# A change to a kernel

A Trainium2 kernel in raw Bass for eight cores. Each change is traced through the code before it is run; then its result is given, and at the end why.

## The inputs

From the reference program:

~~~python
D_MODEL = 1024
BATCH = 8
SEQ = 2048
DEPTH = 2
DEC_BATCH = 128
DEC_SEQ = 1
PAST_LEN = 16384
N_EVEN = (DEPTH + 1) // 2
N_ODD = DEPTH // 2
EPS = 1e-6
MEM_LEN = 256
X_HEADS = 4
X_HEAD_DIM = D_MODEL // X_HEADS
D_A = D_MODEL // 2
CONV_A_W = 31
D_B = D_MODEL // 2
POOL_WINDOWS = (2, 4, 8, 16)
MAX_POOL = 16
POOL_GROUP_DIM = D_B // len(POOL_WINDOWS)
D_C = D_MODEL // 2
C_HEADS = 4
C_HEAD_DIM = D_C // C_HEADS
CHUNK = 128
D_D = D_MODEL // 2
CONV_D_W = 3
D_FF = ((8 * D_MODEL + 3 * 256 - 1) // (3 * 256)) * 256
def setup_inputs(seed: int = 0) -> dict:
    key = jax.random.key(seed)
    ks = iter(jax.random.split(key, 40))
    f_in_even = 2 * D_A + D_B
    f_in_odd = 2 * D_C + 3 * D_D
    return {
        'x_prompt': _nrm(next(ks), (BATCH, SEQ, D_MODEL), 1.0),
        'x_sample': _nrm(next(ks), (DEC_BATCH, DEC_SEQ, D_MODEL), 1.0),
        'mem_prompt': _nrm(next(ks), (BATCH, MEM_LEN, D_MODEL), 1.0),
        'state_convA': _nrm(next(ks), (N_EVEN, DEC_BATCH, CONV_A_W - 1, D_A), 0.5),
        'state_poolB': _nrm(next(ks), (N_EVEN, DEC_BATCH, MAX_POOL - 1, D_B), 1.0),
        'state_convD': _nrm(next(ks), (N_ODD, DEC_BATCH, CONV_D_W - 1, D_D), 0.5),
        'cache_mem_k': _nrm(next(ks), (DEPTH, DEC_BATCH, MEM_LEN, X_HEADS, X_HEAD_DIM), 1.0),
        'cache_mem_v': _nrm(next(ks), (DEPTH, DEC_BATCH, MEM_LEN, X_HEADS, X_HEAD_DIM), 1.0),
        'norm_mix': 1.0 + _nrm(next(ks), (DEPTH, D_MODEL), 0.01),
        'norm_x': 1.0 + _nrm(next(ks), (DEPTH, D_MODEL), 0.01),
        'norm_ffn': 1.0 + _nrm(next(ks), (DEPTH, D_MODEL), 0.01),
        'norm_final': 1.0 + _nrm(next(ks), (D_MODEL,), 0.01),
        'w_in_even': _nrm(next(ks), (N_EVEN, D_MODEL, f_in_even), D_MODEL ** -0.5),
        'conv_a_w': _nrm(next(ks), (N_EVEN, CONV_A_W, D_A), CONV_A_W ** -0.5),
        'conv_a_b': _nrm(next(ks), (N_EVEN, D_A), 0.01),
        'ln_a_g': 1.0 + _nrm(next(ks), (N_EVEN, D_A), 0.01),
        'ln_a_b': _nrm(next(ks), (N_EVEN, D_A), 0.01),
        'pool_b_w': _nrm(next(ks), (N_EVEN, len(POOL_WINDOWS), POOL_GROUP_DIM, POOL_GROUP_DIM), POOL_GROUP_DIM ** -0.5),
        'pool_b_scale': 1.0 + _nrm(next(ks), (N_EVEN, D_B), 0.1),
        'w_out_even': _nrm(next(ks), (N_EVEN, D_A + D_B, D_MODEL), (D_A + D_B) ** -0.5),
        'w_in_odd': _nrm(next(ks), (N_ODD, D_MODEL, f_in_odd), D_MODEL ** -0.5),
        'ln_c_g': 1.0 + _nrm(next(ks), (N_ODD, D_C), 0.01),
        'ln_c_b': _nrm(next(ks), (N_ODD, D_C), 0.01),
        'ws_c': _nrm(next(ks), (N_ODD, C_HEADS, CHUNK, CHUNK), CHUNK ** -0.5),
        'bs_c': 1.0 + _nrm(next(ks), (N_ODD, C_HEADS, CHUNK), 0.01),
        'conv_d_w': _nrm(next(ks), (N_ODD, CONV_D_W, D_D), CONV_D_W ** -0.5),
        'w_out_odd': _nrm(next(ks), (N_ODD, D_C + D_D, D_MODEL), (D_C + D_D) ** -0.5),
        'wq_x': _nrm(next(ks), (DEPTH, D_MODEL, D_MODEL), D_MODEL ** -0.5),
        'wk_x': _nrm(next(ks), (DEPTH, D_MODEL, D_MODEL), D_MODEL ** -0.5),
        'wv_x': _nrm(next(ks), (DEPTH, D_MODEL, D_MODEL), D_MODEL ** -0.5),
        'wo_x': _nrm(next(ks), (DEPTH, D_MODEL, D_MODEL), D_MODEL ** -0.5),
        'w_gate': _nrm(next(ks), (DEPTH, D_MODEL, D_FF), D_MODEL ** -0.5),
        'w_up': _nrm(next(ks), (DEPTH, D_MODEL, D_FF), D_MODEL ** -0.5),
        'w_down': _nrm(next(ks), (DEPTH, D_FF, D_MODEL), D_FF ** -0.5),
    }
~~~

## The kernel

This version passes the check below. Parts that the changes do not touch are left out, as marked.

~~~python
import numpy as np
import concourse.bass as bass
import concourse.mybir as mybir
from concourse.bass_utils import run_bass_kernel_spmd
from contextlib import ExitStack
F32 = mybir.dt.float32
BF16 = mybir.dt.bfloat16
I32 = mybir.dt.int32
ALU = mybir.AluOpType
AF = mybir.ActivationFunctionType
AX = mybir.AxisListType
NCORE = 8
D = 1024
SEQ = 2048
NS = 16
DFF = 2816
EPS = 1e-6
S = "s"
PT4 = (0, 1, 2, 3)
# ... lines 20 to 23 left out
UNITS = [(g, f, n) for g, us in enumerate(FFN) for f, n in us]
LAST = len(UNITS) - 1
F_LAST = range(UNITS[LAST][1], UNITS[LAST][1] + UNITS[LAST][2])
# ... lines 27 to 30 left out
KVH = [(0, 0), (0, 1), (1, 0), (1, 1)]
# ... lines 32 to 50 left out
        self.before = {}
        self.after = {}
# ... lines 53 to 59 left out
    def tick(self, kind, key, by=1, frees=None):
        self.n[kind] += by
        self.value[kind, key] = self.n[kind]
        if frees is not None:
            self.after.setdefault(frees, {})[kind] = self.n[kind]
        return self.sem.get(kind), by
    def land(self, kind, key):
        return self.tick(kind, key, 16)
    def bank(self, key, hold=False):
        while self.turn % 8 in self.held:
            self.turn += 1
        b = self.turn % 8
        self.turn += 1
        if hold:
            self.held.add(b)
        self.bank_of[key] = b
        self.before[key] = self.last[b]
        self.last[b] = key
        return b
# ... lines 79 to 87 left out
    def wait_ge(self, kind, key):
        self.wait_value(kind, self.t.value[kind, key] if self.e.real else self.t.value.get((kind, key), 1))
# ... lines 90 to 93 left out
    def bank(self, key, hold=False):
        b = self.t.bank(key, hold)
        for kind, v in self.t.freed(key):
            self.wait_value(kind, v)
        return b
class Dry:
    real = False
    def then_inc(self, sem, by):
        return self
    def wait_ge(self, sem, v):
        return self
# ... lines 105 to 123 left out
def build_program():
# ... lines 125 to 146 left out
    with ExitStack() as es:
        T = Table()
        def sbt(name, shape, dt):
            return es.enter_context(nc.sbuf_tensor(name, list(shape), dt))
        xT = [sbt("xT%d" % t, [128, 8, 512], F32) for t in PT4]
        xS = sbt("xS", [128, 8, NS], F32)
# ... lines 153 to 156 left out
        ident_f = sbt("ident_f", [128, 128], F32)
# ... lines 158 to 162 left out
        eps_t = sbt("eps_t", [128, 1], F32)
# ... lines 164 to 188 left out
        smv = [sbt("smv%d" % i, [128, 16], F32) for i in range(2)]
        slots = sbt("slots", [128, 12288], F32)
        WW = 11640
        W = sbt("W", [128, WW], F32)
        pb = [es.enter_context(nc.psum_tensor("pb%d" % i, [128, 512], F32)) for i in range(8)]
# ... lines 194 to 209 left out
        def bk(key):
            return pb[T.bank_of[key]]
# ... lines 212 to 245 left out
        sta = ktw[0:120, 0:1024].rearrange("p (j f) -> p j f", f=256)
        wrep = vpw[0:120, 0:256]
# ... lines 248 to 289 left out
        gF = av(W, 30720, [128, D], F32)
        ys = [av(W, 35008, [128, D], F32), av(W, 39104, [128, D], F32), av(hA, 0, [128, D], F32), av(hA, 4096, [128, D], F32)]
        def hbuf(n, t):
            return hT[t] if n[:3] == "ffn" else hT[t % 2]
# ... lines 294 to 299 left out
        def x_ready(n, t):
            if n == "mix0":
                return "a_x", t
            o = {"x0": "m0", "ffn0": "a0", "x1": "m1", "ffn1": "a1"}.get(n)
            if o is not None:
                return "v_add", (o, t)
            return "v_add", ("d", 0, 3, t)
# ... lines 307 to 397 left out
        def sp_hist(p, hf):
            cols = slice(256 * hf, 256 * hf + 256)
# ... lines 400 to 409 left out
        def y_buf(t, s):
            return 0 if t == S else (1 + 4 * t + s) % 4
        def y_steps():
            return [(S, 0)] + [(t, s) for t in PT4 for s in range(4)]
# ... lines 414 to 488 left out
        def pool_kvw(p, h):
            i, hf = KVH[h]
# ... lines 491 to 682 left out
        def pe_x(p, t, blocks):
            e = p.e
            for s in blocks:
                i = xbuf(t, s)
                p.wait_ge(xsem(t, s), (t, s if t > 1 else 3))
                for kq in range(2):
                    b = p.bank(("x", t, s, kq))
                    for k4 in range(4):
                        kc = kq * 4 + k4
# ... lines 692 to 877 left out
        def pe_attn(p, l, mixer_out):
            e = p.e
            sample = pe_attn_sample(p, l)
# ... lines 881 to 892 left out
            def transposed(t, s):
                for i in range(2):
                    T.drop(("s", l, t, s, i))
                p.wait_ge("v_pn", (l, t, s))
                b = p.bank(("pt", l, t, s))
                for h in range(4):
                    for mc in range(2):
                        j = h * 2 + mc
                        i = e.transpose(out=bf(b)[:, j * 128:(j + 1) * 128], in_=Pn[s % 2][:, h, mc * 128:(mc + 1) * 128], identity=ident_b[:])
                i.then_inc(*T.tick("m_pt", (l, t, s)))
# ... lines 903 to 917 left out
            for t in PT4:
                scores(t, 0)
                scores(t, 1)
                if t == 0:
                    p.wait_ge("v_h", ("x%d" % l, S))
                    proj_sample(p, ("qs", l), [lambda kc, f0=f0: Wq[:, kc, f0:f0 + 128] for f0 in range(0, 1024, 128)]).then_inc(*T.tick("m_q", (l, S)))
# ... lines 924 to 928 left out
                next(sample, None)
                transposed(t, 1)
                scores(t, 3)
                filler(t, 2)
# ... lines 933 to 941 stand in the diff
                filler(t, 4)
                next(sample, None)
# ... lines 944 to 951 left out
                if 0 < t < 3:
                    pe_rms(p, "ffn%d" % l, t - 1)
                next(sample, None)
            pe_gu(p, l, 1, 1)
            next(sample, None)
# ... lines 957 to 965 stand in the diff
                pass
            pe_out_sample(p, "a%d" % l, Wo, oS)
            pe_down(p, l, 0, 0, (0, 4))
            pe_rms(p, "ffn%d" % l, S)
            pe_down(p, l, 0, 0, (4, 8))
# ... lines 971 to 1033 left out
        def pe_gu(p, l, f, t):
            u = unit_of(f)
            q = f - UNITS[u][1]
            p.wait_ge("d_gu%d" % (u % 2), (l, u, 1))
            p.wait_ge("v_h", ("ffn%d" % l, t))
            for j, kind in enumerate("gu"):
                proj(p, (kind, l, f, t), lambda kc: gu[u % 2][j][:, kc, q * 128:(q + 1) * 128], hT[t]).then_inc(*T.tick("m_" + kind, (l, f, t)))
# ... lines 1041 to 1045 left out
        def pe_down(p, l, g, t, part=(0, 8), half=None):
            n = g_len(g)
            p.wait_ge("d_dn%d" % (g % 2), (l, g))
            p.wait_ge("v_act", (l, g_first(g) + n - 1, t))
            if t == S:
                b = p.bank(("ds", l, g))
                for oc in range(8):
                    i = group(p, pb[b][:, oc * NS:(oc + 1) * NS], [(dn[g % 2][:, j, oc * 128:(oc + 1) * 128], actS[:, j, :]) for j in range(n)])
                i.then_inc(*T.tick("m_d", (l, g, S)))
                return
            for oc in range(*part):
                tk = slice(0, 512) if half is None else slice(256 * half, 256 * half + 256)
                b = p.bank(("d", l, g, t, oc, half))
                group(p, pb[b][:, tk], [(dn[g % 2][:, j, oc * 128:(oc + 1) * 128], act[:, j, t, tk]) for j in range(n)]).then_inc(*T.tick("m_d", (l, g, t, oc, half)))
                T.tick("m_d", (l, g, t, oc), 0)
        def pe_ffn(p, l):
            side = pe_side(p) if l == 0 else iter(())
            for u in range(2, len(UNITS)):
# ... lines 1064 to 1080 left out
                pe_down(p, l, g, S)
                pe_down(p, l, g, 1)
                pe_rms(p, "mix1", 0)
                pe_down(p, l, g, 2)
                pe_rms(p, "mix1", S)
                pe_rms(p, "mix1", 1)
                pe_down(p, l, g, 3)
# ... lines 1088 to 1116 stand in the diff
        def pe_v(p, t):
            h = hT[t % 2]
            p.wait_ge("v_h", ("mix1", t))
            for s in range(4):
                b = p.bank(("v", t, s))
                group(p, pb[b][:, :], [(h[:, kc, s * 128:(s + 1) * 128], WC[:, kc, 512:1024]) for kc in range(8)]).then_inc(*T.tick("m_v", (t, s)))
        def pe_u(p, t):
            for c in range(4):
                proj(p, ("u", "o", t, c), lambda kc: WC[:, kc, c * 128:(c + 1) * 128], hT[t % 2]).then_inc(*T.tick("m_oddu", (t, c)))
        def pe_chb(p, t):
            for c in range(4):
                p.wait_ge("d_od%d" % (c // 2), 2)
                for k, i in (("c", 1), ("h", 2), ("b", 0)):
                    proj(p, ("od", t, c, k), lambda kc: WD[c // 2][:, kc, i, (c % 2) * 128:(c % 2) * 128 + 128], hT[t % 2]).then_inc(*T.tick("m_odd", (t, c, k)))
        def pe_chb_sample(p):
            proj_sample(p, "chbs", [lambda kc, i=i, c=c: WD[c // 2][:, kc, i, (c % 2) * 128:(c % 2) * 128 + 128] for i in (1, 2, 0) for c in range(4)]).then_inc(
# ... lines 1133 to 1142 left out
        def act_prog(p):
# ... lines 1144 to 1158 left out
            act_rstd(p, "mix0", 0)
            p.wait_ge("m_x", S)
            e.activation(out=xS[:], in_=bk(("x", S))[:, 0:8 * NS].rearrange("p (a t) -> p a t", t=NS), func=AF.Copy).then_inc(*T.tick("a_x", S, frees=("x", S)))
            act_sq(p, "mix0", S)
# ... lines 1163 to 1173 stand in the diff
            act_in(p, 1)
            act_kv(p, 0)
            act_kv(p, 1)
            for t in (1, 2):
                act_x(p, t + 1, (0, 1))
                act_x(p, t + 1, (2, 3))
                act_sq(p, "mix0", t + 1)
# ... lines 1181 to 1202 left out
            for g in range(4):
                i = e.activation(out=yS[:, 4 + g, :], in_=bk("pools")[:, g * NS:(g + 1) * NS], func=AF.Identity, scale=prm[:, C_PBS + g:C_PBS + g + 1])
            i.then_inc(*T.tick("a_pooly", S, frees="pools"))
            act_q(p, 0, 0, 0, 3)
            act_sq(p, "x0", S)
            act_ln(p, 3)
# ... lines 1209 to 1214 stand in the diff
            act_uv_sample(p)
            act_v(p, 0)
# ... lines 1217 to 1233 left out
            act_sq(p, "x1", 1)
            act_rstd(p, "x1", 1)
# ... lines 1236 to 1238 left out
        def act_x(p, t, blocks):
            if t == 3:
# ... lines 1241 to 1257 stand in the diff
                    p.wait_ge("v_h", (p.norm_s, S))
                p.e.activation(out=hS[:], in_=xS[:], func=AF.Square).then_inc(*T.tick("a_sq", (n, S)))
                return
# ... lines 1261 to 1274 stand in the diff
            p.wait_ge("m_rms", (n, t))
            if t == S:
                p.norm_s = n
            elif rstd_of(n, t) is rstd2:
# ... lines 1279 to 1284 left out
            else:
                if p.norm is not None:
                    p.wait_ge("v_h", p.norm)
                p.norm = (n, t)
            p.e.activation(out=r, in_=b[:, 0:NS] if t == S else b[:, :], func=AF.Ln, bias=eps_t[:, 0:1], scale=1.0).then_inc(*T.tick("a_ln", (n, t), frees=("rms", n, t)))
            p.wait_ge("a_ln", (n, t))
            p.e.activation(out=r, in_=r, func=AF.Exp, scale=-0.5).then_inc(*T.tick("a_rstd", (n, t)))
        def act_kv(p, h):
            i, hf = KVH[h]
            for mc in range(2):
# ... lines 1295 to 1299 left out
                p.e.dma_start(out=(o_pk, o_pv)[i][0, mc * 128:(mc + 1) * 128, hf * 512:(hf + 1) * 512], in_=stg[mc]).then_inc(*T.land("d_stg%d" % mc, (h, mc)))
# ... lines 1301 to 1321 left out
        def act_in(p, t):
            e = p.e
            for c in range(4):
# ... lines 1325 to 1328 left out
                p.wait_ge("m_even", (t, c, "z"))
                p.wait_ge("v_zh", (t, "in"))
# ... lines 1331 to 1337 stand in the diff
            p.wait_ge("m_even", S)
            p.e.activation(out=aS[2][:], in_=b[:, 64:128].rearrange("p (c t) -> p c t", t=NS), func=AF.Sigmoid).then_inc(*T.tick("a_sig", S))
            p.e.activation(out=aS[0][:], in_=b[:, 128:192].rearrange("p (c t) -> p c t", t=NS), func=AF.Copy).then_inc(*T.tick("a_zb", S, frees="evs"))
        def act_conv(p, t):
            e = p.e
            for c in range(4):
# ... lines 1344 to 1347 left out
                bias = prm[:, C_AB + c:C_AB + c + 1]
                e.activation(out=ca[:, c, :], in_=b[:, :], func=AF.Identity, bias=bias, scale=1.0).then_inc(*T.tick("a_cab", (t, c, "f"), frees=("conv", t, c)))
                e.activation(out=yTe[:, c, :], in_=b[:, :], func=AF.Identity, bias=bias, scale=1.0).then_inc(*T.tick("a_cab", (t, c), frees=("conv", t, c)))
                e.activation(out=csq[:, c, :], in_=b[:, :], func=AF.Square, bias=bias, scale=1.0).then_inc(*T.tick("a_csq", (t, c), frees=("conv", t, c)))
        def act_pooly(p, t):
            for g in range(4):
                p.wait_ge("m_pool", (t, g))
                p.e.activation(out=yTe[:, 4 + g, :], in_=bk(("pool", t, g))[:, :], func=AF.Identity, scale=prm[:, C_PBS + g:C_PBS + g + 1]).then_inc(
                    *T.tick("a_pooly", (t, g), frees=("pool", t, g)))
        def act_ln(p, t):
# ... lines 1358 to 1362 left out
            e.activation(out=tmp1, in_=b[:, :], func=AF.Square).then_inc(*T.tick("a_lnt", (t, "m2")))
            e.activation(out=tmp2, in_=b[:, :], func=AF.Copy).then_inc(*T.tick("a_lnt", (t, "mu"), frees=("lnm", t)))
            p.wait_ge("v_lnt", t)
            e.activation(out=tmp1, in_=tmp1, func=AF.Ln, bias=eps_t[:, 0:1], scale=1.0).then_inc(*T.tick("a_lnt", (t, "ln")))
            p.wait_ge("a_lnt", (t, "ln"))
            e.activation(out=tmp1, in_=tmp1, func=AF.Exp, scale=-0.5).then_inc(*T.tick("a_lnt", (t, "rs")))
        def act_lny(p, t):
            for c in range(4):
                p.wait_ge("v_lny", (t, c))
                p.e.activation(out=yTe[:, c, :], in_=ca[:, c, :], func=AF.Silu, scale=prm[:, C_LAG + c:C_LAG + c + 1], bias=prm[:, C_LAB + c:C_LAB + c + 1]).then_inc(
                    *T.tick("a_lny", (t, c)))
# ... lines 1374 to 1390 left out
        def act_tok(p, key, stage, nrow, after=None):
# ... lines 1392 to 1395 left out
        def act_q(p, l, t, lo, hi):
            for fc in range(lo, hi):
                p.wait_ge("m_q", (l, t, fc))
                if l and t == 0 and fc == 0:
                    p.wait_ge("v_yg", (3, 3))
                p.e.activation(out=qT[:, fc, :], in_=bk(("q", l, t, fc))[:, :], func=AF.Identity, scale=0.0625).then_inc(*T.tick("a_q", (l, t, fc), frees=("q", l, t, fc)))
        def act_attn(p, l):
            e = p.e
            sample = act_attn_sample(p, l)
            def probs(t, s):
# ... lines 1406 to 1414 left out
                for h in range(4):
                    e.activation(out=Pun[r][:, h, :], in_=bk(("s", l, t, s, h // 2))[:, (h % 2) * 256:(h % 2) * 256 + 256], func=AF.Exp,
                                 bias=sm2[r][:, h:h + 1], scale=1.0, accum_out=sm2[r][:, 4 + h:5 + h]).then_inc(*T.tick("a_p", (l, t, s, h), frees=("s", l, t, s, h // 2)))
            def transposed(t, s):
                p.wait_ge("m_pt", (l, t, s))
                e.activation(out=PT[:, :, s * 128:(s + 1) * 128], in_=bf(T.bank_of["pt", l, t, s]).rearrange("p (a t) -> p a t", t=128), func=AF.Copy).then_inc(
                    *T.tick("a_pt", (l, t, s), frees=("pt", l, t, s)))
            def filler(t, part):
                if part >= 2:
                    if t < 3:
# ... lines 1425 to 1431 stand in the diff
                    p.wait_ge("m_q", (l, S))
                    e.activation(out=qS[:], in_=bk(("qs", l))[:, 0:8 * NS].rearrange("p (a t) -> p a t", t=NS), func=AF.Identity, scale=0.0625).then_inc(
                        *T.tick("a_q", (l, S), frees=("qs", l)))
                probs(t, 1)
# ... lines 1436 to 1459 stand in the diff
                if 0 < t < 3:
                    act_rstd(p, "ffn%d" % l, t - 1)
                next(sample, None)
            act_silu(p, l, 1, 1)
# ... lines 1464 to 1473 stand in the diff
                pass
            act_sq(p, "ffn%d" % l, S)
            act_rstd(p, "ffn%d" % l, S)
            for u in range(2):
                act_silu_sample(p, l, u)
        def act_attn_sample(p, l):
# ... lines 1480 to 1491 left out
            e.activation(out=S_sm, in_=bk(("ss", l))[:, 0:256], func=AF.Exp, bias=sms[:, 0:1], scale=1.0, accum_out=sms[:, 4:5]).then_inc(
# ... lines 1493 to 1506 left out
        def act_silu(p, l, f, t):
            if (f, t) == (0, 0):
                p.silus = 0
                p.before = []
            if len(p.before) >= 2:
                p.wait_ge("v_act", p.before[-2])
            p.wait_ge("m_g", (l, f, t))
            p.e.activation(out=silu_buf(p), in_=bk(("g", l, f, t))[:, :], func=AF.Silu).then_inc(*T.tick("a_silu", (l, f, t), frees=("g", l, f, t)))
            p.before.append((l, f, t))
# ... lines 1516 to 1521 left out
        def act_ffn(p, l):
            side = act_side(p) if l == 0 else iter(())
            for u in range(2, len(UNITS)):
# ... lines 1525 to 1534 left out
                if u % 2 == 0 or g < 3:
                    continue
                act_sq(p, "mix1", 0)
                act_rstd(p, "mix1", 0)
                act_sq(p, "mix1", S)
                act_sq(p, "mix1", 1)
                act_rstd(p, "mix1", S)
# ... lines 1542 to 1586 stand in the diff
            p.e.activation(out=aS[0][:], in_=b[:, 0:64].rearrange("p (c t) -> p c t", t=NS), func=AF.Copy).then_inc(*T.tick("a_vs", "u"))
            p.e.activation(out=aS[1][:], in_=b[:, 64:128].rearrange("p (c t) -> p c t", t=NS), func=AF.Copy).then_inc(*T.tick("a_vs", "v", frees="uvs"))
        def act_v(p, t):
            for s in range(4):
                m = smv[s % 2]
                p.wait_ge("v_vst", (t, s))
                p.e.activation(out=m[:, 10:11], in_=m[:, 9:10], func=AF.Ln, bias=eps_t[:, 0:1], scale=1.0).then_inc(*T.tick("a_vr", (t, s, "ln")))
                p.wait_ge("a_vr", (t, s, "ln"))
                p.e.activation(out=m[:, 10:11], in_=m[:, 10:11], func=AF.Exp, scale=-0.5).then_inc(*T.tick("a_vr", (t, s)))
# ... lines 1596 to 1607 left out
        def dve_prog(p):
            e = p.e
            p.wait_ge("p_const", "ident")
            e.tensor_copy(out=ident_b[:], in_=ident_f[:]).then_inc(*T.tick("v_const", "id"))
            e.tensor_tensor(out=mask32, in0=ident_f[:, 0:32], in1=ident_f[:, 32:64], op=ALU.add).then_inc(*T.tick("v_const", "m1"))
# ... lines 1613 to 1618 stand in the diff
            dve_h(p, "mix0", 0)
            dve_h(p, "mix0", S)
# ... lines 1621 to 1629 left out
            e.tensor_tensor(out=CW, in0=bk("w4")[:, 0:128].unsqueeze(2).to_broadcast([128, 128, 32]), in1=mask32.unsqueeze(1).to_broadcast([128, 128, 32]),
                            op=ALU.mult).then_inc(*T.tick("v_prm", "CW", frees="w4"))
            dve_h(p, "mix0", 1)
            dve_in(p, 1)
            for t in (1, 2):
                dve_out(p, "m0", t - 1)
                dve_h(p, "mix0", t + 1)
# ... lines 1637 to 1654 stand in the diff
            p.wait_ge("m_u", (0, len(UNITS) - 1, S))
            e.tensor_copy(out=bsH, in_=bsF).then_inc(*T.tick("v_const", "bsH"))
# ... lines 1657 to 1659 left out
            e.tensor_scalar(out=bsH, in0=bsH, scalar1=ident_f[0:2, 0:1], scalar2=None, op0=ALU.mult).then_inc(*T.tick("v_const", "bs0"))
            p.wait_ge("v_const", "bs0")
            e.scalar_tensor_tensor(out=bs2, in0=bsF, scalar=ident_f[0:2, 1:2], in1=bsH, op0=ALU.mult, op1=ALU.add).then_inc(*T.tick("v_const", "bs2"))
# ... lines 1663 to 1668 left out
            for t in PT4:
                for h in range(4):
                    p.wait_ge("m_gate", (t, h))
                    p.wait_ge("a_u", (t, h))
                    e.tensor_tensor(out=yTo[:, h, :], in0=u_sb[:, h, :], in1=bk(("gate", t, h))[:, :], op=ALU.mult).then_inc(*T.tick("v_yg", (t, h), frees=("gate", t, h)))
# ... lines 1674 to 1685 left out
        def dve_h(p, n, t):
            e = p.e
            p.wait_ge("a_rstd", (n, t))
            g0 = gcol(n)
            if t == S:
                e.tensor_tensor(out=tS[:], in0=xS[:], in1=rstdS[:].unsqueeze(1).to_broadcast([128, 8, NS]), op=ALU.mult).then_inc(*T.tick("v_ht", n))
                p.wait_ge("v_ht", n)
                e.tensor_tensor(out=hS[:], in0=tS[:], in1=prm[:, g0:g0 + 8].unsqueeze(2).to_broadcast([128, 8, NS]), op=ALU.mult).then_inc(
                    *T.tick("v_h", (n, S)))
                return
            for k in range(8):
                dve_hk(p, n, t, k)
# ... lines 1698 to 1711 left out
        def dve_out(p, n, t, part=(0, 8)):
            for oc in range(*part):
                p.wait_ge("m_out", (n, t, oc))
                p.e.tensor_tensor(out=xT[t][:, oc, :], in0=xT[t][:, oc, :], in1=bk(("out", n, t, oc))[:, :], op=ALU.add).then_inc(
# ... lines 1716 to 1718 left out
        def dve_out_sample(p, n):
            p.wait_ge("m_out", (n, S))
            p.e.tensor_tensor(out=xS[:], in0=xS[:], in1=bk(("out", n, S))[:, 0:8 * NS].rearrange("p (a t) -> p a t", t=NS), op=ALU.add).then_inc(
                *T.tick("v_add", (n, S), frees=("out", n, S)))
        def dve_in(p, t):
            e = p.e
            if t:
                for half in range(2):
                    p.wait_ge("d_z4%d" % half, (t - 1, 3, 3))
# ... lines 1728 to 1730 left out
            for c in range(4):
                b = bk(("ev", t, c, "a"))
                p.wait_ge("a_sig", (t, c))
                if t == 3:
                    e.tensor_tensor(out=zaP[:, c, :], in0=b[:, 482:512], in1=tmp0[:, 482:512], op=ALU.mult).then_inc(*T.tick("v_zh", 3, frees=("ev", t, c, "a")))
                e.tensor_tensor(out=za[:, c, 30:542], in0=b[:, :], in1=tmp0, op=ALU.mult).then_inc(*T.tick("v_za", (t, c), frees=("ev", t, c, "a")))
# ... lines 1737 to 1746 stand in the diff
                e.tensor_copy(out=zaH[:], in_=za[:, :, 512:542]).then_inc(*T.tick("v_zh", (t, "out")))
                p.wait_ge("v_zh", (t, "out"))
# ... lines 1749 to 1755 left out
        def dve_lny(p, t, cs):
            p.wait_ge("a_lnt", (t, "rs"))
            for c in cs:
                p.e.tensor_tensor(out=ca[:, c, :], in0=ca[:, c, :], in1=tmp2, op=ALU.subtract).then_inc(*T.tick("v_lnt", (t, c)))
                p.wait_ge("v_lnt", (t, c))
                p.e.tensor_tensor(out=ca[:, c, :], in0=ca[:, c, :], in1=tmp1, op=ALU.mult).then_inc(*T.tick("v_lny", (t, c)))
        def dve_pool(p, t, g):
# ... lines 1763 to 1770 left out
            e.tensor_tensor(out=Sa[:, 1:527], in0=z[:, 1:527], in1=z[:, 0:526], op=ALU.add).then_inc(*T.tick("v_pool", (t, g, 0)))
            cur = Sa
            for i, (lo, by) in enumerate(((3, 2), (7, 4), (15, 8))[:g]):
                p.wait_ge("v_pool", (t, g, i))
                nxt = Sb if cur is Sa else Sa
                e.tensor_tensor(out=nxt[:, lo:527], in0=cur[:, lo:527], in1=cur[:, lo - by:527 - by], op=ALU.add).then_inc(*T.tick("v_pool", (t, g, i + 1)))
                cur = nxt
            p.wait_ge("v_pool", (t, g, g))
            i = e.scalar_tensor_tensor(out=pooled[:, g, :], in0=cur[:, 15:527], scalar=1.0 / win, in1=z[:, 15:527], op0=ALU.mult, op1=ALU.subtract)
            if t == 0:
                n = win - 1
                i.then_inc(*T.tick("v_pool", (t, g, "p")))
                e.tensor_tensor(out=aS[2][:, 0, 0:n], in0=cur[:, 15:15 + n], in1=invc[:, 0:n], op=ALU.mult).then_inc(*T.tick("v_pool", (t, g, "f")))
# ... lines 1784 to 1794 stand in the diff
            p.wait_ge("m_hist", ("b", hf))
            e.tensor_copy(out=histB[:, cs, :], in_=bk(("histB", hf))[:, 0:32].rearrange("p (c t) -> p c t", t=NS)).then_inc(*T.tick("v_hist", ("B", hf), frees=("histB", hf)))
        def dve_side(p):
# ... lines 1798 to 1808 left out
            e.tensor_tensor(out=std, in0=std, in1=wdrep, op=ALU.mult).then_inc(*T.tick("v_hist", "d0"))
            p.wait_ge("v_hist", "d0")
            e.tensor_tensor(out=std[:, 0, :], in0=std[:, 0, :], in1=std[:, 1, :], op=ALU.add).then_inc(*T.tick("v_hist", "prodD"))
            yield
            p.wait_ge("m_prm", "ws")
            e.tensor_copy(out=wsT[:].rearrange("p h j -> p (h j)"), in_=bk("ws")[:, :]).then_inc(*T.tick("v_prm", "ws", frees="ws"))
            yield
            p.wait_ge("m_hist", "d")
            e.tensor_copy(out=histD[:], in_=bk("histD")[:, 0:64].rearrange("p (c t) -> p c t", t=NS)).then_inc(*T.tick("v_hist", "D", frees="histD"))
# ... lines 1818 to 1846 left out
        def dve_attn(p, l):
            e = p.e
            sample = dve_attn_sample(p, l)
# ... lines 1850 to 1857 left out
            def norm(t, s):
# ... lines 1859 to 1873 left out
            for t in PT4:
# ... lines 1875 to 1899 left out
                next(sample, None)
                next(ahead, None)
                if 0 < t < 3:
                    behind = dve_h_steps(p, "ffn%d" % l, t - 1)
                next(sample, None)
            dve_act(p, l, 1, 1)
            next(sample, None)
# ... lines 1907 to 1915 stand in the diff
                pass
            dve_out_sample(p, "a%d" % l)
            dve_down(p, l, 0, 0, (0, 4))
            dve_h(p, "ffn%d" % l, S)
            dve_down(p, l, 0, 0, (4, 8))
# ... lines 1921 to 1962 left out
        def dve_act(p, l, f, t):
            if (f, t) == (0, 0):
                p.silus = 0
            p.wait_ge("a_silu", (l, f, t))
            p.wait_ge("m_u", (l, f, t))
            g = UNITS[unit_of(f)][0]
            p.e.tensor_tensor(out=act[:, f - g_first(g), t, :], in0=silu_buf(p), in1=bk(("u", l, f, t))[:, :], op=ALU.mult).then_inc(
                *T.tick("v_act", (l, f, t), frees=("u", l, f, t)))
# ... lines 1971 to 1979 left out
        def dve_down(p, l, g, t, part=(0, 8), half=None):
            if t == S:
                p.wait_ge("m_d", (l, g, S))
                p.e.tensor_tensor(out=xS[:], in0=xS[:], in1=bk(("ds", l, g))[:, 0:8 * NS].rearrange("p (a t) -> p a t", t=NS), op=ALU.add).then_inc(
                    *T.tick("v_add", ("d", l, g, S), frees=("ds", l, g)))
                return
            for oc in range(*part):
                tk = slice(0, 512) if half is None else slice(256 * half, 256 * half + 256)
                p.wait_ge("m_d", (l, g, t, oc, half))
                p.e.tensor_tensor(out=xT[t][:, oc, tk], in0=xT[t][:, oc, tk], in1=bk(("d", l, g, t, oc, half))[:, tk], op=ALU.add).then_inc(
                    *T.tick("v_add", ("d", l, g, t), frees=("d", l, g, t, oc, half)))
                T.tick("v_add", ("d", l, g, t, oc, half), 0)
        def dve_ffn(p, l):
            side = dve_side(p) if l == 0 else iter(())
            for u in range(2, len(UNITS)):
# ... lines 1995 to 2011 left out
                dve_down(p, l, g, S)
                dve_down(p, l, g, 1)
                dve_h(p, "mix1", 0)
                dve_down(p, l, g, 2)
                dve_h(p, "mix1", S)
                dve_h(p, "mix1", 1)
                dve_down(p, l, g, 3)
# ... lines 2019 to 2055 stand in the diff
                m = smv[s % 2]
                p.wait_ge("m_v", (t, s))
                e.bn_stats(out=m[:, 0:6], in_=bk(("v", t, s))[:, :]).then_inc(*T.tick("v_vn", (t, s, "st")))
                p.wait_ge("v_vn", (t, s, "st"))
                e.bn_aggr(out=m[:, 8:10], in_=m[:, 0:6]).then_inc(*T.tick("v_vst", (t, s)))
            def scaled(s):
                m, v = smv[s % 2], vt[s % 2]
                p.wait_ge("a_vr", (t, s))
                e.tensor_scalar(out=v, in0=bk(("v", t, s))[:, :], scalar1=m[:, 8:9], scalar2=m[:, 10:11], op0=ALU.subtract, op1=ALU.mult).then_inc(
                    *T.tick("v_vn", (t, s, "n"), frees=("v", t, s)))
                p.wait_ge("v_vn", (t, s, "n"))
                e.tensor_tensor(out=v, in0=v, in1=gC, op=ALU.mult).then_inc(*T.tick("v_vn", (t, s, "g")))
                p.wait_ge("v_vn", (t, s, "g"))
                e.tensor_tensor(out=v, in0=v, in1=bC, op=ALU.add).then_inc(*T.tick("v_vt", (t, s)))
                p.wait_ge("v_vt", (t, s))
                e.tensor_copy(out=vb[:, s, :], in_=v).then_inc(*T.tick("v_vb", (t, s)))
# ... lines 2072 to 2123 left out
        T.sem = {k: es.enter_context(nc.semaphore(k)) for k in SEMS}
# ... lines 2125 to 2184 left out
~~~

## The check

Each version is built for the chip and then run in the instruction-level simulator with its race detector on. The run must end, and the outputs must be finite and agree with the reference within bounds. A version can fail by a data race, a semaphore race, a deadlock, NaN or inf, wrong values, a read of memory that it has not written, or a refusal by the build. The simulator fills memory that was never written with NaN and refuses most reads of bytes that still belong to an earlier tile.

## Change 1, to the kernel above

~~~diff
--- before.py
+++ after.py
@@ -933,9 +933,9 @@
                 next(sample, None)
                 if t < 2:
                     pe_rms(p, "x%d" % l, t + 2)
+                transposed(t, 2)
                 if t == 3:
                     pe_rms(p, "ffn%d" % l, 2)
-                transposed(t, 2)
                 filler(t, 3)
                 next(sample, None)
                 transposed(t, 3)
@@ -957,9 +957,11 @@
             pe_out(p, "a%d" % l, Wo, oT, 3)
             next(sample, None)
             pe_gu(p, l, 0, 2)
+            next(sample, None)
+            pe_gu(p, l, 1, 2)
             pe_rms(p, "ffn%d" % l, 3)
             next(sample, None)
-            for f, t in ((1, 2), (2, 0), (2, 1), (0, 3), (2, 2), (1, 3), (2, 3), (3, 0), (3, 1), (3, 2), (3, 3)):
+            for f, t in ((2, 0), (2, 1), (2, 2), (0, 3), (1, 3), (2, 3), (3, 0), (3, 1), (3, 2), (3, 3)):
                 pe_gu(p, l, f, t)
                 next(sample, None)
             for _ in sample:
@@ -1088,29 +1090,37 @@
         def pe_end(p):
             p.wait_ge("d_gu%d" % (LAST % 2), (1, LAST, 1))
             pe_gu_sample(p, 1, LAST)
-            for t in PT4:
+            for t in (0, 1):
                 for f in F_LAST:
                     pe_gu(p, 1, f, t)
                 pe_down(p, 1, 3, t - 1 if t else S)
-                if t:
-                    pe_y(p, t - 2 if t > 1 else S)
-            pe_down(p, 1, 3, 3, half=0)
-            pe_y(p, 2)
-            pe_down(p, 1, 3, 3, half=1)
-            pe_y(p, 3)
-        def pe_y(p, t):
+            pe_y(p, S, 0)
+            for t in (2, 3):
+                for i, f in enumerate(F_LAST):
+                    pe_gu(p, 1, f, t)
+                    pe_y(p, t - 2, i)
+                pe_down(p, 1, 3, t - 1, (0, 4))
+                pe_y(p, t - 2, 3)
+                pe_down(p, 1, 3, t - 1, (4, 8))
+            for half in range(2):
+                pe_down(p, 1, 3, 3, (0, 4), half)
+                pe_y(p, 2, 2 * half)
+                pe_down(p, 1, 3, 3, (4, 8), half)
+                pe_y(p, 2, 2 * half + 1)
+            for s in range(4):
+                pe_y(p, 3, s)
+        def pe_y(p, t, s):
             n = NS if t == S else 128
-            for s in range(1 if t == S else 4):
-                for kq in range(2):
-                    if t == S:
-                        p.wait_ge("v_add", ("d", 1, 3, S))
-                    else:
-                        p.wait_ge("v_add", ("d", 1, 3, t, 4 * kq + 3, None) if t < 3 else ("d", 1, 3, 3, 4 * kq + 3, s // 2))
-                    b = p.bank(("y", t, s, kq))
-                    for k4 in range(4):
-                        kc = kq * 4 + k4
-                        i = p.e.transpose(out=pb[b][0:n, k4 * 128:(k4 + 1) * 128], in_=xS[:, kc, :] if t == S else xT[t][:, kc, s * 128:(s + 1) * 128], identity=ident_f[:])
-                    i.then_inc(*T.tick("m_y", (t, s, kq)))
+            for kq in range(2):
+                if t == S:
+                    p.wait_ge("v_add", ("d", 1, 3, S))
+                else:
+                    p.wait_ge("v_add", ("d", 1, 3, t, 4 * kq + 3, None) if t < 3 else ("d", 1, 3, 3, 4 * kq + 3, s // 2))
+                b = p.bank(("y", t, s, kq))
+                for k4 in range(4):
+                    kc = kq * 4 + k4
+                    i = p.e.transpose(out=pb[b][0:n, k4 * 128:(k4 + 1) * 128], in_=xS[:, kc, :] if t == S else xT[t][:, kc, s * 128:(s + 1) * 128], identity=ident_f[:])
+                i.then_inc(*T.tick("m_y", (t, s, kq)))
         def pe_uv_sample(p):
             p.wait_ge("v_h", ("mix1", S))
             proj_sample(p, "uvs", [lambda kc, f0=f0: WC[:, kc, f0:f0 + 128] for f0 in range(0, 1024, 128)]).then_inc(*T.tick("m_oddu", S))
@@ -1163,11 +1173,11 @@
             act_rstd(p, "mix0", S)
             act_in(p, 0)
             act_x(p, 1, range(4))
+            act_sq(p, "mix0", 1)
             for mc in range(2):
                 p.wait_ge("m_mem", mc)
                 e.activation(out=memT[:, :, mc * 128:(mc + 1) * 128], in_=bf(T.bank_of["mem", mc]).rearrange("p (a t) -> p a t", t=128), func=AF.Copy).then_inc(
                     *T.tick("a_mem", mc, frees=("mem", mc)))
-            act_sq(p, "mix0", 1)
             act_rstd(p, "mix0", 1)
             act_pooly(p, 0)
             act_conv(p, 0)
@@ -1209,6 +1219,7 @@
             act_q(p, 0, 0, 3, 5)
             act_kt(p)
             act_rstd(p, "x0", S)
+            act_q(p, 0, 0, 5, 8)
             act_lny(p, 3)
             act_attn(p, 0)
             act_ffn(p, 0)
@@ -1241,17 +1252,19 @@
                 for mc in range(2):
                     p.wait_ge("d_stg%d" % mc, (3, mc))
             for s in blocks:
-                for kq in range(2):
+                for kq in range(1 if t == 0 else 2):
                     p.wait_ge("m_x", (t, s, kq))
                     p.e.activation(out=xT[t][:, kq * 4:kq * 4 + 4, s * 128:(s + 1) * 128], in_=bk(("x", t, s, kq))[:, :].rearrange("p (a t) -> p a t", t=128), func=AF.Copy).then_inc(
                         *T.tick("a_x", t, frees=("x", t, s, kq)))
                 if t == 0:
                     T.tick("a_x", (0, s), 0)
                     p.wait_ge("a_x", (0, s))
+                    p.wait_ge("v_prm", ("x", s))
                     p.e.activation(out=hT[0][:, :, s * 128:(s + 1) * 128], in_=xT[0][:, :, s * 128:(s + 1) * 128], func=AF.Square).then_inc(*T.tick("a_sq", ("mix0", 0)))
-        def act_sq(p, n, t):
-            halves = n[:3] == "ffn" and t == 3
-            if not halves:
+        def act_sq(p, n, t, half=None):
+            if half == 0:
+                p.wait_ge("v_add", ("a" + n[3], t, 3))
+            else:
                 p.wait_ge(*x_ready(n, t))
             if t == S:
                 if p.norm_s is not None:
@@ -1261,14 +1274,12 @@
             after = h_free(n, t)
             if after is not None:
                 p.wait_ge(*after)
-            if halves:
+            if n[:3] == "ffn" and t == 3:
                 p.wait_ge("v_act", (int(n[3]), 1, 1))
-                p.wait_ge("v_add", ("a" + n[3], 3, 3))
-                p.e.activation(out=hbuf(n, t)[:, 0:4, :], in_=xT[t][:, 0:4, :], func=AF.Square)
-                p.wait_ge(*x_ready(n, t))
-                p.e.activation(out=hbuf(n, t)[:, 4:8, :], in_=xT[t][:, 4:8, :], func=AF.Square).then_inc(*T.tick("a_sq", (n, t)))
-                return
-            p.e.activation(out=hbuf(n, t), in_=xT[t][:], func=AF.Square).then_inc(*T.tick("a_sq", (n, t)))
+            ks = slice(0, 8) if half is None else slice(4 * half, 4 * half + 4)
+            i = p.e.activation(out=hbuf(n, t)[:, ks, :], in_=xT[t][:, ks, :], func=AF.Square)
+            if half != 0:
+                i.then_inc(*T.tick("a_sq", (n, t)))
         def act_rstd(p, n, t):
             r = rstd_of(n, t)
             b = bk(("rms", n, t))
@@ -1331,7 +1342,9 @@
                 e.activation(out=zb[:, c, 15:527], in_=bk(("ev", t, c, "z"))[:, :], func=AF.Copy).then_inc(*T.tick("a_zb", (t, c), frees=("ev", t, c, "z")))
                 if c == 1 and t:
                     act_ln(p, t - 1)
-            if t:
+                if c == 2 and t == 3:
+                    act_lny(p, 2)
+            if 0 < t < 3:
                 act_lny(p, t - 1)
         def act_in_sample(p):
             b = bk("evs")
@@ -1425,7 +1438,8 @@
                         act_q(p, l, t + 1, *((0, 3), (3, 6), (6, 8))[part - 2])
                     else:
                         act_silu(p, l, *((0, 0), (0, 1), (1, 0))[part - 2])
-            act_q(p, l, 0, 5 if l == 0 else 0, 8)
+            if l:
+                act_q(p, l, 0, 0, 8)
             for t in PT4:
                 probs(t, 0)
                 if t == 0:
@@ -1436,24 +1450,28 @@
                 next(sample, None)
                 transposed(t, 0)
                 probs(t, 2)
+                if t == 3:
+                    act_sq(p, "ffn%d" % l, 2, 0)
                 next(sample, None)
                 norm = ("x%d" % l, t + 2) if t < 2 else ("ffn%d" % l, 2) if t == 3 else None
                 if norm is not None:
-                    act_sq(p, *norm)
+                    act_sq(p, *norm, *((1,) if t == 3 else ()))
                 transposed(t, 1)
                 probs(t, 3)
                 filler(t, 2)
                 next(sample, None)
-                if norm is not None:
+                if norm is not None and t < 3:
                     act_rstd(p, *norm)
                 transposed(t, 2)
+                if t == 3:
+                    act_rstd(p, *norm)
                 filler(t, 3)
                 next(sample, None)
                 transposed(t, 3)
                 filler(t, 4)
+                next(sample, None)
                 if 0 < t < 3:
                     act_sq(p, "ffn%d" % l, t - 1)
-                next(sample, None)
                 for e_ in range(8):
                     p.wait_ge("m_o", (l, t, e_))
                     e.activation(out=oT[:, e_, :], in_=bk(("o", l, t, e_))[:, :], func=AF.Copy).then_inc(*T.tick("a_o", (l, t, e_), frees=("o", l, t, e_)))
@@ -1464,10 +1482,13 @@
             next(sample, None)
             next(sample, None)
             act_silu(p, l, 0, 2)
-            act_sq(p, "ffn%d" % l, 3)
+            act_sq(p, "ffn%d" % l, 3, 0)
+            act_sq(p, "ffn%d" % l, 3, 1)
+            next(sample, None)
+            act_silu(p, l, 1, 2)
             act_rstd(p, "ffn%d" % l, 3)
             next(sample, None)
-            for f, t in ((1, 2), (2, 0), (2, 1), (0, 3), (2, 2), (1, 3), (2, 3), (3, 0), (3, 1), (3, 2), (3, 3)):
+            for f, t in ((2, 0), (2, 1), (2, 2), (0, 3), (1, 3), (2, 3), (3, 0), (3, 1), (3, 2), (3, 3)):
                 act_silu(p, l, f, t)
                 next(sample, None)
             for _ in sample:
@@ -1542,45 +1563,41 @@
                 act_rstd(p, "mix1", 1)
         def act_end(p):
             act_silu_sample(p, 1, LAST)
-            for t in PT4:
+            for t in (0, 1):
                 for f in F_LAST:
                     act_silu(p, 1, f, t)
-                if t:
-                    act_y(p, t - 2 if t > 1 else S)
-            act_y(p, 2)
-            act_y(p, 3)
-        def act_y(p, tile):
-            e = p.e
-            def rstd_y(i):
-                t, s = steps[i]
-                n = NS if t == S else 128
-                m = smv[i % 2]
-                p.wait_ge("v_ys", (t, s))
-                if i >= 2:
-                    p.wait_ge("v_y", steps[i - 2])
-                e.activation(out=m[0:n, 3:4], in_=m[0:n, 2:3], func=AF.Ln, bias=eps_t[0:n, 0:1], scale=1.0 / D).then_inc(*T.tick("a_yr", (t, s, "ln")))
-                p.wait_ge("a_yr", (t, s, "ln"))
-                e.activation(out=m[0:n, 3:4], in_=m[0:n, 3:4], func=AF.Exp, scale=-0.5).then_inc(*T.tick("a_yr", (t, s)))
+            act_y(p, S, 0)
+            for t in (2, 3):
+                for i, f in enumerate(F_LAST):
+                    act_silu(p, 1, f, t)
+                    act_y(p, t - 2, i)
+                act_y(p, t - 2, 3)
+            for t in (2, 3):
+                for s in range(4):
+                    act_y(p, t, s)
+        def act_y(p, t, s):
+            e = p.e
             steps = y_steps()
-            if tile == S:
+            i = steps.index((t, s))
+            n = NS if t == S else 128
+            b = y_buf(t, s)
+            m = smv[i % 2]
+            if t == S:
                 p.wait_ge("m_out", ("a1", S))
-            if tile == 0:
+            if t == 0:
                 p.wait_ge("m_u", (1, F_LAST[-1], 0))
-            for i, (t, s) in enumerate(steps):
-                if t != tile:
-                    continue
-                n = NS if t == S else 128
-                b = y_buf(t, s)
-                if i >= 4:
-                    p.wait_ge("d_oy%d" % b, steps[i - 4])
-                for kq in range(2):
-                    p.wait_ge("m_y", (t, s, kq))
-                    e.activation(out=ys[b][0:n, kq * 512:(kq + 1) * 512], in_=bk(("y", t, s, kq))[0:n, :], func=AF.Square, accum_out=smv[i % 2][0:n, kq:kq + 1]).then_inc(
-                        *T.tick("a_ysq", (t, s)))
-                if i and s:
-                    rstd_y(i - 1)
-                if s == 3 or t == S:
-                    rstd_y(i)
+            if i >= 2:
+                p.wait_ge("v_y", steps[i - 2])
+            if i >= 4:
+                p.wait_ge("d_oy%d" % b, steps[i - 4])
+            for kq in range(2):
+                p.wait_ge("m_y", (t, s, kq))
+                e.activation(out=ys[b][0:n, kq * 512:(kq + 1) * 512], in_=bk(("y", t, s, kq))[0:n, :], func=AF.Square, accum_out=m[0:n, kq:kq + 1]).then_inc(
+                    *T.tick("a_ysq", (t, s)))
+            p.wait_ge("v_ys", (t, s))
+            e.activation(out=m[0:n, 3:4], in_=m[0:n, 2:3], func=AF.Ln, bias=eps_t[0:n, 0:1], scale=1.0 / D).then_inc(*T.tick("a_yr", (t, s, "ln")))
+            p.wait_ge("a_yr", (t, s, "ln"))
+            e.activation(out=m[0:n, 3:4], in_=m[0:n, 3:4], func=AF.Exp, scale=-0.5).then_inc(*T.tick("a_yr", (t, s)))
         def act_uv_sample(p):
             b = bk("uvs")
             p.wait_ge("m_oddu", S)
@@ -1613,6 +1630,10 @@
             e.tensor_tensor(out=m32b, in0=ident_f[:, 64:96], in1=ident_f[:, 96:128], op=ALU.add).then_inc(*T.tick("v_const", "m2"))
             p.wait_ge("v_const", "m2")
             e.tensor_tensor(out=mask32, in0=mask32, in1=m32b, op=ALU.add).then_inc(*T.tick("v_const", "m3"))
+            for s in range(4):
+                p.wait_ge("m_x", (0, s, 1))
+                e.tensor_copy(out=xT[0][:, 4:8, s * 128:(s + 1) * 128], in_=bk(("x", 0, s, 1))[:, :].rearrange("p (a t) -> p a t", t=128)).then_inc(
+                    *T.tick("v_prm", ("x", s), frees=("x", 0, s, 1)))
             p.wait_ge("m_prm", "prm")
             e.tensor_copy(out=prm[:], in_=bk("prm")[:, 0:NPRM]).then_inc(*T.tick("v_prm", "prm", frees="prm"))
             p.wait_ge("v_prm", "prm")
@@ -1637,18 +1658,20 @@
                 dve_in(p, t + 1)
                 if t == 1:
                     dve_in_sample(p)
+            dve_taps(p, 0)
             dve_h(p, "x0", 0)
             dve_out(p, "m0", 2)
             dve_hist(p, 0)
+            dve_taps(p, 1)
             dve_hist(p, 1)
             dve_sconv(p)
-            dve_h(p, "x0", 1)
             dve_ln_sample(p, "a", aS[3])
             dve_pool_sample(p)
+            dve_h(p, "x0", 1)
             dve_out_sample(p, "m0")
             dve_lnvar(p, 3)
+            dve_lny(p, 3, range(4))
             dve_h(p, "x0", S)
-            dve_lny(p, 3, range(4))
             dve_attn(p, 0)
             dve_ffn(p, 0)
             p.wait_ge("d_bs", 0)
@@ -1737,10 +1760,10 @@
                 if t and c == 1:
                     dve_lnvar(p, t - 1)
                 if t and c == 2:
-                    dve_lny(p, t - 1, range(2))
+                    dve_lny(p, t - 1, range(4 if t == 3 else 2))
                 elif c == 1 or t == 0 and c < 3:
                     dve_pool(p, t, 0 if t else c)
-            if t:
+            if 0 < t < 3:
                 dve_lny(p, t - 1, range(2, 4))
             p.wait_ge("v_za", (t, 3))
             if t < 3:
@@ -1784,11 +1807,12 @@
                 p.wait_ge("v_pool", (t, g, "f"))
                 i = e.tensor_tensor(out=pooled[:, g, 0:n], in0=aS[2][:, 0, 0:n], in1=z[:, 15:15 + n], op=ALU.subtract)
             i.then_inc(*T.tick("v_pooled", (t, g)))
+        def dve_taps(p, hf):
+            p.wait_ge("d_hista", (hf, 7))
+            p.e.tensor_tensor(out=sta, in0=sta, in1=wrep.unsqueeze(1).to_broadcast([120, 4, 256]), op=ALU.mult).then_inc(*T.tick("v_hist", ("prod", hf)))
         def dve_hist(p, hf):
             e = p.e
             cs = slice(2 * hf, 2 * hf + 2)
-            p.wait_ge("d_hista", (hf, 7))
-            e.tensor_tensor(out=sta, in0=sta, in1=wrep.unsqueeze(1).to_broadcast([120, 4, 256]), op=ALU.mult).then_inc(*T.tick("v_hist", ("prod", hf)))
             p.wait_ge("m_hist", ("a", hf))
             e.tensor_tensor(out=histA[:, cs, :], in0=bk(("histA", hf))[:, 0:32].rearrange("p (c t) -> p c t", t=NS),
                             in1=prm[:, C_AB + 2 * hf:C_AB + 2 * hf + 2].unsqueeze(2).to_broadcast([128, 2, NS]), op=ALU.add).then_inc(*T.tick("v_hist", ("A", hf), frees=("histA", hf)))
@@ -1907,9 +1931,11 @@
             dve_out(p, "a%d" % l, 3)
             next(sample, None)
             dve_act(p, l, 0, 2)
+            next(sample, None)
+            dve_act(p, l, 1, 2)
             dve_h(p, "ffn%d" % l, 3)
             next(sample, None)
-            for f, t in ((1, 2), (2, 0), (2, 1), (0, 3), (2, 2), (1, 3), (2, 3), (3, 0), (3, 1), (3, 2), (3, 3)):
+            for f, t in ((2, 0), (2, 1), (2, 2), (0, 3), (1, 3), (2, 3), (3, 0), (3, 1), (3, 2), (3, 3)):
                 dve_act(p, l, f, t)
                 next(sample, None)
             for _ in sample:
@@ -2019,37 +2045,43 @@
         def dve_end(p):
             dve_act_sample(p, 1, LAST)
             p.wait_ge("d_gf", 0)
-            for t in PT4:
+            for t in (0, 1):
                 for f in F_LAST:
                     dve_act(p, 1, f, t)
                 dve_down(p, 1, 3, t - 1 if t else S)
-                if t:
-                    dve_y(p, t - 2 if t > 1 else S)
-            dve_down(p, 1, 3, 3, half=0)
-            dve_y(p, 2)
-            dve_down(p, 1, 3, 3, half=1)
-            dve_y(p, 3)
-        def dve_y(p, t):
-            e = p.e
+            dve_y(p, S, 0)
+            for t in (2, 3):
+                for i, f in enumerate(F_LAST):
+                    dve_act(p, 1, f, t)
+                    dve_y(p, t - 2, i)
+                dve_down(p, 1, 3, t - 1, (0, 4))
+                dve_y(p, t - 2, 3)
+                dve_down(p, 1, 3, t - 1, (4, 8))
+            for half in range(2):
+                dve_down(p, 1, 3, 3, (0, 4), half)
+                dve_y(p, 2, 2 * half)
+                dve_down(p, 1, 3, 3, (4, 8), half)
+                dve_y(p, 2, 2 * half + 1)
+            for s in range(4):
+                dve_y(p, 3, s)
+            dve_yscale(p, 3, 3)
+        def dve_y(p, t, s):
+            steps = y_steps()
+            i = steps.index((t, s))
             n = NS if t == S else 128
-            steps = y_steps()
-            def total(s):
-                m = smv[steps.index((t, s)) % 2]
-                p.wait_ge("a_ysq", (t, s))
-                e.tensor_tensor(out=m[0:n, 2:3], in0=m[0:n, 0:1], in1=m[0:n, 1:2], op=ALU.add).then_inc(*T.tick("v_ys", (t, s)))
-            def scaled(s):
-                m = smv[steps.index((t, s)) % 2]
-                p.wait_ge("a_yr", (t, s))
-                for kq in range(2):
-                    cols = slice(kq * 512, (kq + 1) * 512)
-                    e.scalar_tensor_tensor(out=ys[y_buf(t, s)][0:n, cols], in0=bk(("y", t, s, kq))[0:n, :], scalar=m[0:n, 3:4], in1=gF[0:n, cols], op0=ALU.mult,
-                                           op1=ALU.mult).then_inc(*T.tick("v_y", (t, s), frees=("y", t, s, kq)))
-            count = 1 if t == S else 4
-            for s in range(count):
-                total(s)
-                if s:
-                    scaled(s - 1)
-            scaled(count - 1)
+            m = smv[i % 2]
+            p.wait_ge("a_ysq", (t, s))
+            p.e.tensor_tensor(out=m[0:n, 2:3], in0=m[0:n, 0:1], in1=m[0:n, 1:2], op=ALU.add).then_inc(*T.tick("v_ys", (t, s)))
+            if i:
+                dve_yscale(p, *steps[i - 1])
+        def dve_yscale(p, t, s):
+            n = NS if t == S else 128
+            m = smv[y_steps().index((t, s)) % 2]
+            p.wait_ge("a_yr", (t, s))
+            for kq in range(2):
+                cols = slice(kq * 512, (kq + 1) * 512)
+                p.e.scalar_tensor_tensor(out=ys[y_buf(t, s)][0:n, cols], in0=bk(("y", t, s, kq))[0:n, :], scalar=m[0:n, 3:4], in1=gF[0:n, cols], op0=ALU.mult,
+                                         op1=ALU.mult).then_inc(*T.tick("v_y", (t, s), frees=("y", t, s, kq)))
         def dve_v(p, t):
             e = p.e
             def stats(s):
~~~

### Trace

1. Hunks in order.
 - PE attention: `pe_rms(p, "ffn%d" % l, 2)` goes behind `transposed(t, 2)`. The FFN list moves (1,2) ahead of the t=3 norm and places (2,2) ahead of (0,3).
 - `pe_end`/`pe_y`: final-output transposes are called per 128-token block and interleaved with gate/up and down projections. Touches `pb`, `m_y`, `m_d`.
 - ACT head: `act_sq(mix0,1)` moves ahead of the memT copies, and `act_q(0,0,5..8)` ahead of `act_lny(3)`.
 - `act_x`: for t=0 the kq=1 copies go to DVE, with a `v_prm` wait.
 - `act_sq`: gains `half`.
 - `act_in`: the t=3 `act_lny` moves to c==2.
 - `act_attn`: ffn,2 square split and rstd moved; the list as on PE.
 - `act_end`/`act_y`: per block, touching `smv`, `ys`, `a_ysq`, `a_yr`.
 - DVE head: four PSUM copies into xT[0]; `dve_taps` split out; sample steps, `dve_lny` moved.
 - `dve_end`/`dve_y`/`dve_yscale`: per block, with scaling delayed by one block.

2. New DVE copies into xT[0]. `e.tensor_copy(out=xT[0][:, 4:8, ...], in_=bk(("x", 0, s, 1))...)` waits `m_x (0,s,1)` and increments `v_prm ("x", s)`, with `frees=("x",0,s,1)`. Can the ACT square over all eight kc read early? `p.wait_ge("v_prm", ("x", s))` stands before it, and `a_x (0,s)` covers kc 0..3. For `x_ready("mix0",0)`, `a_x` alone no longer covers kc 4..7. Later readers go through the rms of t=0, which follows those squares and so the DVE copies. The operands are fp32 PSUM to SBUF on VectorE, which is legal. Can DVE block there? Its earlier `v_const` work needs only `ident_f`, and PE makes the transposes independently of prm on DVE in the printed lines. This closes.

3. `act_sq` halves. Half 0 waits `("a"+n[3], t, 3)` and half 1 waits `x_ready`; only half 1 increments `a_sq`. ScalarE is strict FIFO by the Trainium skill's page on TensorE, and the passing form also put one increment after two squares. The key ("a0",2,3) must be ticked in `dve_out`, whose tail (1716 to 1718) is left out; ("a0",3,3) is used by the earlier version. Whether PE's `pe_out` of t=2 stands before the sample step is likewise in left-out lines. The printed lines show no fault.

4. FFN order. PE, ACT and DVE all run (0,2), (1,2), norm 3, (2,0), (2,1), (2,2), (0,3), (1,3), and so on. `silu_buf` counts in the same order on both engines. ACT squares t=3 between silu (0,2) and (1,2), with DVE's `dve_out(a,3)` ahead of `dve_act(0,2)`. No cycle shows.

5. `dve_taps`. It still waits `d_hista (hf,7)` and multiplies `sta` in place. Can taps(1) come before `sta` has been reloaded? `d_hista (1,7)` is the reload's own landing, and the reload follows PE's use of product 0, which does not need `dve_hist(0)` in the printed lines. `dve_lny` at t=3 runs all four c at c==2, and ACT's `act_lny(2)` follows at c==2; its `v_lny` comes from there. These close.

6. End phase, bookkeeping. `dve_y(t,s)` does the sum, then `if i: dve_yscale(p, *steps[i - 1])`. The banks of block i are freed only there: `frees=("y", t, s, kq)` sits on the `scalar_tensor_tensor` in `dve_yscale`. ACT's `a_ysq` carries no frees. The removed form ended with `scaled(count - 1)`, which freed each tile's last block inside its own call. Now block (0,3) is freed inside `dve_y(1,0)`, after `p.wait_ge("a_ysq", (1, 0))`.

7. Question: does PE ever need a bank of block i to issue block i+1? `bank` takes `self.turn % 8`, waiting on whatever frees the bank's previous key. `pe_gu` takes one bank for "g" and one for "u", `pe_y` two, `pe_down` one per oc. Number from `pe_y(S,0)` as 0, with F_LAST of three (blocks 0, 1, 2 plus 3):
 - y(S) 0,1; g/u 2,3; y(0,0) 4,5; g/u 6,7; y(0,1) 8,9; g/u 10,11; y(0,2) 12,13;
 - d(1) oc 0..3: 14..17; y(0,3) 18,19; d(1) oc 4..7: 20..23;
 - t=3: g/u 24,25; y(1,0) 26,27.

 First trips: y(0,1) at 8,9 takes over y(S), freed in `dve_y(0,0)`, whose inputs are already issued. y(0,2) at 12,13 takes over y(0,0), freed in `dve_y(0,1)`. d(1) oc 2,3 at 16,17 take over y(0,1), freed in `dve_y(0,2)`, already issued. d(1) oc 4,5 at 20,21 take over y(0,2), freed in `dve_y(0,3)`, also issued. These all proceed.

8. Now positions 26,27. 26 − 18 = 8, so y(1,0) kq=0 gets the bank of y(0,3) kq=0. PE waits there for `v_y (0,3)`. On DVE that increment comes from `dve_yscale(p, 0, 3)`, reached only inside `dve_y(1,0)` after `a_ysq (1,0)`. ACT's `act_y(1,0)` first waits `v_y` of steps[i-2] = (0,2), which is met, then `m_y (1,0,0)`, which PE has not issued. So PE waits for DVE, DVE for ACT, ACT for PE.

9. Does the count depend on F_LAST? The distance from y(0,3) to y(1,0) is 2 (own banks) + 4 (d oc 4..7) + 2 (one g/u pair) = 8 whatever its length. Held banks could change it: `while self.turn % 8 in self.held` skips them, which makes the ring smaller and only moves the stall earlier. `freed` is left out, but `before` and `after` are printed and the wait follows from them. The `Dry` pass does not block, so the build is not stopped by this.

10. A later place agrees. From y(1,3) at a, a+1: d(2) oc 4..7 take a+2..a+5, and d(3) half 0 takes a+6..a+9, so its oc 2 wants bank a, freed only in `dve_y(2,0)`, while DVE first waits in `dve_down(3,(0,4),0)` for that oc. A second cycle.

11. Other accesses: `smv[i % 2]` reuse is held by `v_y` of i−2, and `ys` reuse by `d_oy` of i−4. Step 8's cycle is in program order on three engines and so occurs on every schedule, before any later fault; the forecast is a run that stops in the final-output phase, with PE waiting for the bank of y(0,3).

Verdict before the run: it deadlocks (chance of passing: 4 in 100).

### Result

The version deadlocked.

~~~text
DeadlockException: Deadlock detected!
simulate(): machine quiescent with 5 timeline(s) still parked — deadlock:
  Core 0: ACT waits for PE, PE waits for DVE, DVE waits for ACT.
  Core 0: ACT is stuck at I-15740 (EventSemaphore, just before kernel.py:1595): m_y (Sem187) is 10 and must be >= 11. PE I-13368 (Matmult, kernel.py:1122) would add 1, but comes 4 instructions after I-13364, where PE is stuck; 23 more instructions would add to it.
  Core 0: PE is stuck at I-13364 (EventSemaphore, just before kernel.py:1122): v_y (Sem253) is 8 and must be >= 9. DVE I-18802 (TensorScalarPtr, kernel.py:2083) would add 1, but comes 3 instructions after I-18799, where DVE is stuck; 25 more instructions would add to it.
  Core 0: DVE is stuck at I-18799 (EventSemaphore, just before kernel.py:2074): a_ysq (Sem217) is 10 and must be >= 12. ACT I-15741 (Activation, kernel.py:1595) would add 1, but comes 1 instruction after I-15740, where ACT is stuck; 23 more instructions would add to it.
  Core 0: PL is stuck at I-19225 (EventSemaphore, just after kernel.py:571): barrier_Pool_Activation_PE_DVE_SP_gather (Sem96) is 0 and must be >= 4. ACT I-19216 (Drain, just after kernel.py:1600) would add 1, but comes 125 instructions after I-15740, where ACT is stuck; 3 more instructions would add to it.
  Core 0: SP is stuck at I-296 (EventSemaphore, just before kernel.py:421): v_y (Sem253) is 8 and must be >= 10. DVE I-18802 (TensorScalarPtr, kernel.py:2083) would add 1, but comes 3 instructions after I-18799, where DVE is stuck; 25 more instructions would add to it.
~~~

## Trying a fix

Step 8 found it: ACT lacks `m_y` 11, block (1,0); PE lacks `v_y` 9, block (0,3); DVE lacks `a_ysq` 12. A repair must scale each tile's last block inside its own `dve_y`, which also opens step 10's cycle; other blocks may stay delayed.

~~~diff
--- before.py
+++ after.py
@@ -2065,5 +2065,4 @@
             for s in range(4):
                 dve_y(p, 3, s)
-            dve_yscale(p, 3, 3)
         def dve_y(p, t, s):
             steps = y_steps()
@@ -2073,6 +2072,8 @@
             p.wait_ge("a_ysq", (t, s))
             p.e.tensor_tensor(out=m[0:n, 2:3], in0=m[0:n, 0:1], in1=m[0:n, 1:2], op=ALU.add).then_inc(*T.tick("v_ys", (t, s)))
-            if i:
+            if s:
                 dve_yscale(p, *steps[i - 1])
+            if s == 3 or t == S:
+                dve_yscale(p, t, s)
         def dve_yscale(p, t, s):
             n = NS if t == S else 128
~~~

Blocks (0,3) and (1,3) now give `v_y` after only their own `a_yr`, which ACT reaches from `v_ys` of the same block. Delayed blocks meet their successor within eight banks, also in the half phase. All 17 blocks are still scaled once and in order, so the `v_y` counts stay at 34. The remaining risk is a race or wrong value in the final-output phase, or in left-out lines, that the stop hid. Chance of passing: 88 in 100.

The patched version passed the check.

The run confirms that both rings are gone (not run on a chip). The patch cures the fault, giving up the delayed scaling at each tile's last block, where DVE now waits for ACT's `a_yr` at once. "must scale each tile's last block inside its own `dve_y`" is too strong: only (0,3) and (1,3) needed earlier scaling, and any place before the wait that closes each ring would do. For S and (2,3) it adds order.

## Why change 1 failed

The rule is that an engine which frees a rotating bank may not first wait for work that the producer can issue only once it has been given that bank. It comes from the code: `bank` deals eight banks in turn, and only `frees=("y", t, s, kq)` frees a final-output bank. Before the change the closing `scaled(count - 1)` of the old `dve_y` protected these lines.

The Trainium skill's overview of the architecture states that engines synchronise only through semaphores, and its page on TensorE gives in-order queues on ScalarE and VectorE and matmuls in program order, so a chip would hang too (not run).

The trace in hindsight. The forecast before the first run was right. Step 8 decided it, with step 6's finding that the previous block is freed only after the new block's wait.

Step 10's second cycle holds on recount (d(3) half 0 oc 2 at a+8); no failing run reached it. In the patched version block (1,3) is scaled inside `dve_y(1, 3)`, ahead of the second part of d(2), which removes it.

Step 9's doubt about held banks is settled: the stall stands where eight free banks put it. Steps 2, 3 and 5 rested partly on left-out lines; the patched version, which leaves their hunks unchanged, passed.

To carry over. When a change delays the instruction that frees a rotating PSUM bank until after the next block's wait, count the banks the producer takes between the two blocks, on every path of the interleaving. If the count brings the same bank round before that wait can be met, the engines wait in a ring.
